# A change to a kernel

A Trainium2 kernel in raw Bass. Each change is traced through the code before it is run; then its result is given, and at the end why.

## The inputs

From the reference program:

~~~python
D_MODEL = 2048
BATCH = 1
SEQ = 256
DEPTH = 1
DEC_BATCH = 8
DEC_SEQ = 8
PAST_LEN = 2048
PAGE_SIZE = 128
HEAD_DIM = 128
CONV_WIDTH = (D_MODEL * 3) // 8
POOL_WIDTH = D_MODEL // 4
CHUNK_WIDTH = D_MODEL - CONV_WIDTH - POOL_WIDTH
CONV_K = 3
CHUNK = 128
N_CHUNK_HEADS = CHUNK_WIDTH // HEAD_DIM
POOL_WINDOWS = (2, 4, 8, 16)
N_POOL_GROUPS = len(POOL_WINDOWS)
POOL_GROUP_DIM = POOL_WIDTH // N_POOL_GROUPS
POOL_BUF = max(POOL_WINDOWS) - 1
IN_WIDTH = 3 * CONV_WIDTH + 2 * CHUNK_WIDTH + POOL_WIDTH
N_EXPERT_GROUPS = 4
EXPERTS_PER_GROUP = 4
N_EXPERTS = N_EXPERT_GROUPS * EXPERTS_PER_GROUP
TOP_K_EXPERT = 2
D_EXPERT = D_MODEL // 4
ALPHA = (2 * DEPTH) ** 0.25
BETA = (8 * DEPTH) ** -0.25
LN_EPS = 1e-5
kernel_name = "hybrid_conv_chunkmlp_pool_hmoe_step"
_drawn_inputs = setup_inputs
def setup_inputs(seed: int = 0) -> dict:
    key = jax.random.key(seed)
    ks = jax.random.split(key, 26)
    f = jnp.float32
    nrm = lambda k, s: jax.random.normal(k, s, f)
    return {
        "x_prompt": nrm(ks[0], (BATCH, SEQ, D_MODEL)),
        "x_sample": nrm(ks[1], (DEC_BATCH, DEC_SEQ, D_MODEL)),
        "state_conv": nrm(ks[2], (DEPTH, DEC_BATCH, CONV_K - 1, CONV_WIDTH)),
        "state_pool": nrm(ks[3], (DEPTH, DEC_BATCH, POOL_BUF, POOL_WIDTH)),
        "w_in": nrm(ks[4], (DEPTH, D_MODEL, IN_WIDTH)) * D_MODEL ** -0.5,
        "conv_w": nrm(ks[5], (DEPTH, CONV_K, CONV_WIDTH)) * CONV_K ** -0.5,
        "sgu_ln_g": 1.0 + 0.1 * nrm(ks[6], (DEPTH, CHUNK_WIDTH)),
        "sgu_ln_b": 0.01 * nrm(ks[7], (DEPTH, CHUNK_WIDTH)),
        "sgu_w": nrm(ks[8], (DEPTH, N_CHUNK_HEADS, CHUNK, CHUNK)) * CHUNK ** -0.5,
        "sgu_b": 1.0 + 0.1 * nrm(ks[9], (DEPTH, N_CHUNK_HEADS, CHUNK)),
        "pool_w": nrm(ks[10], (DEPTH, N_POOL_GROUPS, POOL_GROUP_DIM, POOL_GROUP_DIM)) * POOL_GROUP_DIM ** -0.5,
        "pool_scale": 1.0 + 0.1 * nrm(ks[11], (DEPTH, POOL_WIDTH)),
        "w_out": nrm(ks[12], (DEPTH, D_MODEL, D_MODEL)) * (D_MODEL ** -0.5 * BETA),
        "ln1_g": 1.0 + 0.1 * nrm(ks[13], (DEPTH, D_MODEL)),
        "ln1_b": 0.01 * nrm(ks[14], (DEPTH, D_MODEL)),
        "router_group_w": nrm(ks[15], (DEPTH, D_MODEL, N_EXPERT_GROUPS)) * D_MODEL ** -0.5,
        "router_group_b": 0.01 * nrm(ks[16], (DEPTH, N_EXPERT_GROUPS)),
        "router_expert_w": nrm(ks[17], (DEPTH, D_MODEL, N_EXPERTS)) * D_MODEL ** -0.5,
        "router_expert_b": 0.01 * nrm(ks[18], (DEPTH, N_EXPERTS)),
        "expert_w_gate": nrm(ks[19], (DEPTH, N_EXPERTS, D_MODEL, D_EXPERT)) * D_MODEL ** -0.5,
        "expert_w_up": nrm(ks[20], (DEPTH, N_EXPERTS, D_MODEL, D_EXPERT)) * D_MODEL ** -0.5,
        "expert_w_down": nrm(ks[21], (DEPTH, N_EXPERTS, D_EXPERT, D_MODEL)) * (D_EXPERT ** -0.5 * BETA),
        "ln2_g": 1.0 + 0.1 * nrm(ks[22], (DEPTH, D_MODEL)),
        "ln2_b": 0.01 * nrm(ks[23], (DEPTH, D_MODEL)),
    }
def setup_inputs(seed=0):
    import zlib
    import numpy as np
    out = dict(_drawn_inputs(seed))
    spreads = {}
    factors = {'sgu_ln_b': 5.804,
     'ln1_b': 3.563,
     'router_group_b': 8.0,
     'router_expert_b': 14.886,
     'ln2_b': 5.779}
    for name, (base, spread) in spreads.items():
        noise = np.random.default_rng([zlib.crc32(name.encode()), seed]).standard_normal(out[name].shape)
        drawn = base * np.exp(spread * noise) if base else spread * noise
        out[name] = __import__('jax').numpy.asarray(drawn.astype(out[name].dtype))
    for name, factor in factors.items():
        out[name] = (out[name] * factor).astype(out[name].dtype)
    return out
~~~

## The kernel

This version passes the check below. Parts that the changes do not touch are left out, as marked.

~~~python
import concourse.bass as bass
from concourse import mybir
FP32 = mybir.dt.float32
F32R = mybir.dt.float32r
INT32 = mybir.dt.int32
ALU = mybir.AluOpType
ACT = mybir.ActivationFunctionType
AXX = mybir.AxisListType.X
P = 128
ALPHA = 2 ** 0.25
EPS = 1e-5
class Tally:
    def __init__(self, sem):
        self.sem, self.value, self.base, self.per = sem, 0, 0, None
    def inc(self, instruction):
        instruction.then_inc(self.sem, 1)
        self.value = self.value + 1
        self.base += 1
        return self.value
    def enter(self, turn, per):
        self.start, self.per = self.base, per
        self.value = self.base + turn * per
    def leave(self, turns):
        assert self.base - self.start == self.per, (self.base - self.start, self.per)
        self.base = self.value = self.start + self.per * turns
def hybrid_trunk_kernel(nc, x_prompt, x_sample, state_conv, state_pool, w_in, conv_w, sgu_ln_g,
# ... lines 27 to 30 left out
    D = x_prompt.shape[2]
    SEQ = x_prompt.shape[1]
    NB, NT = x_sample.shape[0:2]
    NTOK = SEQ + NB * NT
    TILES = [(0, P), (P, P), (SEQ, NTOK - SEQ)]
    KT = D // P
    CONV = state_conv.shape[3]
    POOL = state_pool.shape[3]
    CHW = D - CONV - POOL
    CT, HT, PT = CONV // P, CHW // P, POOL // P
# ... lines 41 to 45 left out
    GW = 2 * P
    CK = 8
    CH = CK * GW
    RING = 3
    G_P, G_V, G_U, G_H, G_C, G_B, G_O = 0, 2, 5, 8, 11, 14, 17
    G_END = G_O + D // GW
    CHUNKS1 = 2 * G_END
    TB0 = 6
# ... lines 54 to 57 left out
    USE = {name: n for n, name in enumerate(uses)}
    USE_O = len(uses)
    C = 64
    HD = D // 2
    HK = KT // 2
# ... lines 63 to 72 left out
    KB = 1024
    base = (nc.sbuf_base + 63) // 64 * 64
    def at(name, offset, shape, dt=FP32):
        return nc.alloc_sbuf_tensor_at(name, shape, dt, offset=base + offset, align_bytes=4)
    RAW0 = 0
    RING_HI = RAW0 + 24 * KB
# ... lines 79 to 81 left out
    XA = T0 + 24 * KB
    XT_B = KT * NTOK * 4
    YT_HI0, YT_LO0 = XA + 2 * XT_B, XA + 3 * XT_B
    MISC = XA + 4 * XT_B + 6 * KB
    raw = [at(f"raw{s}", RAW0 + s * 8 * KB, [P, CH]) for s in range(3)]
    slot_at = [EARLY0, EARLY0 + 16 * KB, T0 + 32 * KB, T0, T0 + 16 * KB, RAW0 + 16 * KB, RAW0 + 32 * KB,
               YT_HI0 + 22 * KB, TOK0, RAW0, XA + 24 * KB]
    gu_w = [at(f"gu_w{s}", slot_at[s], [P, 2, CH]) for s in range(FIRST)]
    down_w = [at(f"down_w{s}", slot_at[s], [P, 2, D]) for s in range(FIRST)]
    aln_g = at("aln_g", RAW0, [P, D])
    aln_b = at("aln_b", RAW0 + 8 * KB, [P, D])
    xg = [at("xg0", MISC - 8 * KB, [P, D]), at("xg1", TOK0 + 16 * KB, [P, D])]
    w_hi = [at(f"w_hi{s}", RING_HI + s * 8 * KB, [P, CH], F32R) for s in range(RING)]
    w_lo = [at(f"w_lo{s}", RAW0 + s * 8 * KB, [P, CH], F32R) for s in range(RING)]
# ... lines 96 to 103 stand in the diff
    zext = at("zext", T0, [P, CT, ZW])
    convt = at("convt", T0 + CT * ZW * 4, [P, CT, NTOK])
    PX0 = T0 + CT * ZW * 4 + CT * ROW
    pext = at("pext", PX0, [P, PT, PW])
# ... lines 108 to 120 left out
    spool_nat = at("spool_nat", YT_HI0 + 12 * ROW, [NB * PBUF, POOL])
    poolw = at("poolw", YT_HI0 + 12 * ROW + POOL * 4, [P, PT, P])
    vT = at("vT", YT_HI0 + 6 * ROW, [P, HT, NTOK])
    pdiff = at("pdiff", YT_LO0, [P, PT, NTOK])
    pnew = at("pnew", YT_LO0 + 4 * ROW, [P, PT, NB * NT])
    mixu = at("mixu", YT_LO0, [P, HT, NTOK])
    sg_g = at("sg_g", YT_LO0 + 6 * ROW, [P, CHW])
    sg_b = at("sg_b", YT_LO0 + 6 * ROW + CHW * 4, [P, CHW])
    z_out = at("z_out", PX0, [2 + 2 * NB, CONV])
# ... lines 130 to 136 stand in the diff
    ln_lo = at("ln_lo", LATE + 14 * KB, [16, 512], F32R)
    ln_hi = at("ln_hi", LATE + 12 * KB, [16, 512], F32R)
    tmp = at("tmp", MISC, [P, PT, NTOK])
    CO = MISC + PT * ROW
    ident = at("ident", CO, [P, P])
    before = at("before", CO + 512, [P, P])
# ... lines 143 to 147 left out
    vmv = at("vmv", CO + 2352, [P, 3, 2])
# ... lines 149 to 152 left out
    xstats = at("xstats", MISC, [P, 3, 8, 6])
# ... lines 154 to 224 left out
    ps = nc.alloc_psum_tensor("ps", [P, 8, 512], FP32)
    S = nc.alloc_semaphore
    act_step = S("act_step")
    raw_full = [S(f"raw_full{s}") for s in range(3)]
    unit_full = [S(f"unit_full{s}") for s in range(FIRST)]
    ring_used = S("ring_used")
    hi_ready, lo_ready = S("hi_ready"), S("lo_ready")
    first_half = S("first_half")
    w_used = S("w_used")
# ... lines 234 to 239 left out
    tb_full = [S(f"tb_full{b}") for b in range(2)]
    tb_free = [S(f"tb_free{b}") for b in range(2)]
    x_full, xhi_ready, xlo_ready = S("x_full"), S("xhi_ready"), S("xlo_ready")
    pair_free = [S(f"pair_free{k}") for k in range(3)]
    dve_step = S("dve_step")
    yhi_ready, ylo_ready = S("yhi_ready"), S("ylo_ready")
    diff_ready, z_ready = S("diff_ready"), S("z_ready")
# ... lines 247 to 252 stand in the diff
    gb_nat_in = S("gb_nat_in")
    rw_ready, sums_ready, both_made = S("rw_ready"), S("sums_ready"), S("both_made")
    norm_ready = S("norm_ready")
    zT_full, zT_ready = S("zT_full"), S("zT_ready")
# ... lines 257 to 284 left out
    def tb(n):
        return n % 2, n // 2 + 1
    def wait_read(eng, *names):
        for name in names:
            b, full = tb(USE[name])
            eng.wait_ge(tb_free[b], full)
    def wait_group_read(eng, g):
        eng.wait_ge(pair_free[g % 3], g // 3 + 1)
    win_v = w_in[0].rearrange("(p t) n -> p t n", t=KT)
# ... lines 294 to 300 stand in the diff
    def small_inputs(sp):
        sp.dma_start(par_nat[0:3 * CT, :], conv_w[0].rearrange("k (j p) -> (k j) p", p=P))\
           .then_inc(par_in, 16)
        sp.dma_start(par_nat[3 * CT:3 * CT + PT, :], pool_scale[0].rearrange("(j p) -> j p", p=P))\
# ... lines 305 to 338 left out
    def sp_program(sp):
        def load_x(i):
            m = TILES[i][1]
            sp.dma_start(tok[0:m, i, :], x_tiles[i]).then_inc(x_in[i], 16)
# ... lines 343 to 345 left out
        for c in range(2 * G_O):
            if c == 3:
                small_inputs(sp)
            if c >= RING:
                sp.wait_ge(w_used, c - RING + 1)
            g, h = c // 2, c % 2
            col = COL_P + GW * g if g < G_V else COL_V - CONV * ((g - G_V) // 3) + GW * ((g - G_V) % 3)
            sp.dma_start(raw[c % 3][:, :].rearrange("p (t n) -> p t n", t=CK),
                         win_v[:, CK * h:CK * h + CK, col:col + GW]).then_inc(raw_full[c % 3], 16)
            if c in (12, 16, 20, 24):
                load_half(sp, (c - 12) // 8, (c - 12) // 4 % 2)
# ... lines 357 to 365 stand in the diff
                if o == 6:
                    sp.wait_ge(ylo_ready, 7)
                    sp.wait_ge(small_out, 16 * (4 + NB))
                load_half(sp, 2 + (o - 4) // 2, o % 2)
    def pool_program(pool):
        pool.memset(ident[:, :], 0.0).then_inc(pool_const, 1)
# ... lines 372 to 383 left out
        pool.affine_select(out=ws_nat[:, :, :], in_=ws_nat[:, :, :], compare_op=ALU.is_ge, fill=0.0,
                           base=0, pattern=[[0, HT], [-1, P]], channel_multiplier=1)\
            .then_inc(pool_const, 1)
# ... lines 387 to 400 stand in the diff
            wl = w_lo[k][:, :].rearrange("p (t n) -> p t n", t=CK)
            for t in range(CK):
                kt = CK * halves[n] + t
                for f in range(2):
                    out = ps[:, 2 * pair + f, 0:NTOK]
                    col = slice(P * f, P * (f + 1))
                    pe.matmul(out, wh[:, t, col], hi[:, kt, :], start=(n == 0 and t == 0), stop=False)
                    pe.matmul(out, wh[:, t, col], lo[:, kt, :], start=False, stop=False)
                    last = pe.matmul(out, wl[:, t, col], hi[:, kt, :], start=False,
                                     stop=(n == 1 and t == CK - 1))
                if t == CK - 1:
                    last.then_inc(w_used, 1)
                if between:
                    between(CK * n + t)
    def first_products(pe):
        hi, lo = xT_hi, xT_lo
        pe.wait_ge(xlo_ready, 12)
        for n in range(2):
            wh = w_hi[n][:, :].rearrange("p (t n) -> p t n", t=CK)
            wl = w_lo[n][:, :].rearrange("p (t n) -> p t n", t=CK)
# ... lines 421 to 424 left out
            for t in range(CK):
# ... lines 426 to 428 left out
                for f in range(2):
                    out, col = ps[:, f, 0:NTOK], slice(P * f, P * (f + 1))
                    pe.matmul(out, wh[:, t, col], hi[:, kt, :], start=(n == 0 and t == 0), stop=False)
                    pe.matmul(out, wh[:, t, col], lo[:, kt, :], start=False, stop=False)
            pe.wait_ge(lo_ready, n + 1)
            for t in range(CK):
                kt = CK * n + t
                for f in range(2):
                    out, col = ps[:, f, 0:NTOK], slice(P * f, P * (f + 1))
                    last = pe.matmul(out, wl[:, t, col], hi[:, kt, :], start=False,
                                     stop=(n == 1 and t == CK - 1))
            last.then_inc(w_used, 1)
    def pe_mixer(pe):
        def bank_of(n, add=0):
            b, full = tb(n)
            if n >= 2:
                pe.wait_ge(tb_free[b], full - 1 + add)
            return b, ps[:, TB0 + b, :]
        pe.wait_ge(pool_const, 6)
        for i, (t0, m) in enumerate(TILES):
            pe.wait_ge(x_in[i], 16)
            for q in range(4):
                n = 4 * i + q
                if n >= 8:
                    pe.wait_ge(xlo_ready, n - 7)
                for t in range(4):
# ... lines 455 to 461 stand in the diff
        b, bank = bank_of(USE["par"])
        n = 3 * CT + PT
        pe.transpose(bank[:, 0:n], par_nat[:, :], ident[0:n, 0:n]).then_inc(tb_full[b], 1)
        pe.wait_ge(state_in, 32)
        b, bank = bank_of(USE["spool"])
        for j in range(PT):
            last = pe.transpose(bank[:, P * j:P * j + NB * PBUF], spool_nat[:, P * j:P * (j + 1)],
                                ident[0:NB * PBUF, 0:NB * PBUF])
        last.then_inc(tb_full[b], 1)
        b, bank = bank_of(USE["sconv"])
# ... lines 472 to 474 left out
        last.then_inc(tb_full[b], 1)
        group_products(pe, 2, X, (0, 1))
        pe.wait_ge(diff_ready, 1)
        for j in range(PT):
            b, bank = bank_of(USE[f"pool{j}"])
            pe.matmul(bank[:, 0:NTOK], poolw[:, j, :], pdiff[:, j, :], start=True, stop=True)\
              .then_inc(tb_full[b], 1)
        b, bank = bank_of(USE["pout0"])
# ... lines 483 to 485 left out
        last.then_inc(tb_full[b], 1)
        b, bank = bank_of(USE["pout1"])
        for j in range(PT):
            last = pe.transpose(bank[0:64, P * j:P * (j + 1)], pnew[:, j, :], ident[:, :])
        last.then_inc(tb_full[b], 1)
        group_products(pe, 3, X, (0, 1))
        pe.wait_ge(pool_const, 11)
        for n, heads in enumerate((range(0, 4), range(4, HT))):
# ... lines 494 to 496 left out
            last.then_inc(tb_full[b], 1)
        b, bank = bank_of(USE["wsb"])
        for h in range(HT):
            last = pe.transpose(bank[0:64, 64 * h:64 * (h + 1)], wsb_nat[:, h, :], ident[0:64, 0:64])
        last.then_inc(tb_full[b], 1)
# ... lines 502 to 504 left out
        for i, (t0, m) in enumerate(TILES):
            for q, heads in enumerate((range(0, 4), range(4, HT))):
# ... lines 507 to 510 left out
                last.then_inc(tb_full[b], 1)
        group_products(pe, 6, X, (0, 1))
        def mix_head(h):
# ... lines 514 to 517 left out
            pe.matmul(bank[:, SEQ:NTOK], vtok[0:64, 2, head], wsbT[:, h, :], start=True, stop=True)\
              .then_inc(tb_full[b], 1)
# ... lines 520 to 524 left out
        group_products(pe, 7, X, (0, 1), between=heads_between)
        with pe.Fori(0, 3) as s:
            for i in range(3):
                group_products(pe, G_H + i, X, (0, 1), s, 3)
        pe.wait_ge(z_ready, 1)
        for n, tiles in enumerate((range(0, 4), range(4, CT))):
            b, bank = bank_of(USE[f"z{n}"])
            for j in tiles:
# ... lines 533 to 563 stand in the diff
        if c >= RING:
            act.wait_ge(w_used, c - RING + 1 + turn * per)
        act.activation(w_hi[k][:, :], raw[k][:, :], ACT.Copy).then_inc(hi_ready, 1)
    def split_lo(dve, c, turn=0, per=0):
        k = c % 3
        if c == 0:
            dve.wait_ge(first_half, 1)
        dve.wait_ge(hi_ready, c + 1 + turn * per)
# ... lines 572 to 580 stand in the diff
        def copy_use(name, out, in_of):
            b, full = tb(USE[name])
            act.wait_ge(tb_full[b], full)
            act.activation(out, in_of(ps[:, TB0 + b, :]), ACT.Copy).then_inc(tb_free[b], 1)
        def copy_group(g, out):
            pair = g % 3
            act.wait_ge(w_used, 2 * g + 2)
# ... lines 588 to 594 stand in the diff
                act.wait_ge(x_full, n + 1)
                act.activation(xT_hi[:, 4 * q:4 * q + 4, t0:t0 + m],
                               ps[:, n % 8, :].rearrange("p (t c) -> p t c", t=4)[:, :, 0:m],
                               ACT.Copy).then_inc(xhi_ready, 1)
        act.wait_ge(raw_full[0], 16)
        act.activation(w_hi[0][:, 0:CH // 2], raw[0][:, 0:CH // 2], ACT.Copy).then_inc(first_half, 1)
        act.activation(w_hi[0][:, CH // 2:CH], raw[0][:, CH // 2:CH], ACT.Copy).then_inc(hi_ready, 1)
        def sample_new(g2, width, hist):
            return g2.rearrange("p j (b t) -> p j b t", b=NB)[:, :, :, hist:hist + NT]
        for g in range(G_O + 1):
            if g > 0:
                split_hi(act, 2 * g)
            if g == 2:
                copy_use("par", parT[:, :], lambda bank: bank[:, 0:3 * CT + PT])
                for j in range(PT):
                    b, full = tb(USE["spool"])
                    act.wait_ge(tb_full[b], full)
                    out = pext[:, j, PBUF + SEQ:PW].rearrange("p (b t) -> p b t", b=NB)
                    act.activation(out[:, :, 0:PBUF],
                                   ps[:, TB0 + b, P * j:P * j + NB * PBUF].rearrange("p (b t) -> p b t", b=NB),
                                   ACT.Copy).then_inc(tb_free[b] if j == PT - 1 else act_step, 1)
# ... lines 616 to 621 left out
            if g in (1, 2):
                k = g - 1
                act.wait_ge(w_used, 2 * k + 2)
                if k == 0:
                    act.wait_ge(dve_step, 1)
                bank2 = ps[:, 2 * k:2 * k + 2, :]
# ... lines 628 to 631 left out
                for f in range(2):
# ... lines 633 to 636 left out
                    last.then_inc(pair_free[k] if f else act_step, 1)
# ... lines 638 to 678 left out
            if g == 17:
                wait_group_read(act, g - 1)
                y_hi(4, 2)
                copy_use("z0", z_out[:, 0:4 * P], lambda bank: bank[0:2 + 2 * NB, :])
                copy_use("z1", z_out[:, 4 * P:CONV], lambda bank: bank[0:2 + 2 * NB, 0:CONV - 4 * P])
                wait_read(act, "z0", "z1")
                act.dma_start(new_conv_prompt[0, 0], z_out[0:2, :]).then_inc(small_out, 16)
                act.dma_start(new_conv_sample[0].rearrange("b r c -> (b r) c"), z_out[2:2 + 2 * NB, :])\
                   .then_inc(small_out, 16)
                act.dma_start(rg_nat[:, :, :], rg_w[0].rearrange("(p t) n -> p t n", t=KT)).then_inc(rw_in, 16)
# ... lines 689 to 722 stand in the diff
        link(dve.memset(pext[:, :, :], 0.0))
        link(dve.memset(vmv[:, :, :], 1.0))
        dve.wait_ge(pool_const, 9)
        link(dve.reciprocal(rcount[:, :], rcount[:, :]))
        for i, (t0, m) in enumerate(TILES):
# ... lines 728 to 739 left out
        for g in range(G_O + 2):
            if g > 0:
                split_lo(dve, 2 * g)
            if g == 3:
                wait_read(dve, "par")
                for j in range(PT):
                    b, full = tb(USE[f"pool{j}"])
                    dve.wait_ge(tb_full[b], full)
                    dve.tensor_scalar(tmp[:, j, :], ps[:, TB0 + b, 0:NTOK],
                                      parT[:, 3 * CT + j:3 * CT + j + 1], None, ALU.mult)\
                       .then_inc(tb_free[b], 1)
# ... lines 751 to 783 left out
            if g == 6:
# ... lines 785 to 793 left out
                for i, (t0, m) in enumerate(TILES):
# ... lines 795 to 797 left out
                    dve.scalar_tensor_tensor(out=vtok[0:m, i, :], in0=vtok[0:m, i, :],
                                             scalar=vrstd[0:m, i:i + 1], in1=sg_b[0:m, :],
                                             op0=ALU.mult, op1=ALU.add).then_inc(vn_ready, 1)
            if g == 7:
                dve.wait_ge(bias_in, 16)
                for h in range(HT):
                    b, full = tb(USE[f"mix{h}"])
                    dve.wait_ge(tb_full[b], full)
# ... lines 806 to 808 left out
                    dve.tensor_tensor(new(mixu[:, h, :]), new(ps[:, TB0 + b, 0:NTOK]),
                                      sgu_bias[:, h:h + 1, 0:NT].to_broadcast([P, NB, NT]), ALU.add)\
                       .then_inc(tb_free[b], 1)
            if g in (7, 8, 9):
                k, pair = g - 7, (g - 2) % 3
                if k == 0:
                    dve.wait_ge(dve_step, steps.value)
                wait_read(dve, f"mix{2 * k}", f"mix{2 * k + 1}")
                dve.wait_ge(w_used, 2 * (g - 2) + 2)
                dve.tensor_tensor(tmp[:, 0:2, :], ps[:, 2 * pair:2 * pair + 2, 0:NTOK],
                                  mixu[:, 2 * k:2 * k + 2, :], ALU.mult).then_inc(pair_free[pair], 1)
# ... lines 820 to 827 left out
            if g in (13, 14, 15):
                k, pair = g - 13, (g - 2) % 3
                wait_group_read(dve, G_H + k)
                dve.wait_ge(w_used, 2 * (g - 2) + 2)
                two = slice(2 * k, 2 * k + 2)
# ... lines 833 to 840 left out
                last.then_inc(pair_free[pair], 1)
# ... lines 842 to 850 left out
            if g == 15:
                link(dve.tensor_copy(zlast[:, :, 0:2], zext[:, :, SEQ:SEQ + 2]))
                for r in range(2):
                    last = dve.tensor_copy(
                        zlast[:, :, 2:].rearrange("p j (b r) -> p j b r", b=NB)[:, :, :, r],
                        zext[:, :, 2 + SEQ:ZW].rearrange("p j (b t) -> p j b t", b=NB)[:, :, :, NT + r])
# ... lines 857 to 859 left out
            for k in {16: (0,), 17: (1, 2)}.get(g, ()):
                src = G_B + k
                pair = src % 3
                dve.wait_ge(w_used, 2 * src + 2)
# ... lines 864 to 897 stand in the diff
        dve.tensor_reduce(fold[:, :], ident[:, :].rearrange("p (j n) -> p n j", j=RQ)[:, 0:NR, :],
                          AXX, ALU.add).then_inc(rw_ready, 1)
        for k, to in enumerate((rw, rwb)):
            part = gb_nat[:, k, :].unsqueeze(2)
            for col, n, w in ((0, NG, rg_nat), (NG, NE, re_nat)):
                last = dve.tensor_tensor(to[:, :, col:col + n], w[:, :, :], part.to_broadcast([P, KT, n]), ALU.mult)
                if k == 0:
                    last.then_inc(rw_ready, 1)
                else:
                    steps.inc(last)
        dve.wait_ge(dve_step, steps.value)
        dve.wait_ge(rw_ready, 4)
        for k, w in enumerate((rw, rwb)):
            dve.tensor_reduce(sums[:, k, :], w[:, :, 0:NR].rearrange("p t n -> p n t"), AXX, ALU.add)\
# ... lines 912 to 922 stand in the diff
        dve.scalar_tensor_tensor(out=norm_bias[:, :], in0=vmv[:, :, 0], scalar=-1.0, in1=vrstd[:, :],
                                 op0=ALU.mult, op1=ALU.mult).then_inc(norm_ready, 1)
        dve.wait_ge(norm_ready, 1)
        return steps, link
    y_tiles = [y_prompt[0, 0:P, :], y_prompt[0, P:SEQ, :], y_sample.rearrange("b t d -> (b t) d")]
    ACC, Y, GU, MS, COUNTS, INFO = 0, 4, 6, 7, 4, 5
# ... lines 929 to 934 left out
    def sp_experts(sp):
        sp.wait_ge(w_used, CHUNKS1)
        order = [EARLY, EARLY + 1, SLOTS, EARLY + 2, SLOTS + 1, SLOTS - 1] + list(range(FIRST, len(ORDER)))
        for i in order:
# ... lines 939 to 945 stand in the diff
            if i == SLOTS + 1:
                sp.wait_ge(raw_made, 1)
            if i >= FIRST:
# ... lines 949 to 960 left out
    def pool_experts(pool):
        pool.wait_ge(ylo_ready, 7)
        for k, src in enumerate((ln1_g, ln1_b)):
            pool.dma_start(gb_nat[:, k, :], src[0].rearrange("(p t) -> p t", t=KT)).then_inc(gb_nat_in, 16)
# ... lines 965 to 972 left out
        pool.wait_ge(w_used, CHUNKS1)
        pool.memset(lgT[:, NTOK:3 * P], 0.0).then_inc(lgT_pad, 1)
# ... lines 975 to 977 left out
        def gather(g):
            pool.wait_ge(xg_zero, g % 2 + 1)
            pool.wait_ge(rows_ready, g + 1)
            pool.indirect_dma_start(
                out=xg[g % 2][:, :], out_offset=None, in_=z_dram,
                in_offset=bass.IndirectOffsetOnAxis(ap=row[g][:, 0:1], axis=0),
                bounds_check=NTOK - 1, oob_is_err=False).then_inc(gathered, 16)
        def scatter(g):
            pool.wait_ge(z_normed, g + 1)
            pool.indirect_dma_start(
                out=y_prompt[0], out_offset=bass.IndirectOffsetOnAxis(ap=row[g][:, 0:1], axis=0),
                in_=xg[g % 2][:, :], in_offset=None,
                bounds_check=SEQ - 1, oob_is_err=False).then_inc(out_done, 16)
            pool.indirect_dma_start(
                out=y_tiles[2], out_offset=bass.IndirectOffsetOnAxis(ap=sample_row[g][:, 0:1], axis=0),
                in_=xg[g % 2][:, :], in_offset=None,
                bounds_check=NTOK - SEQ - 1, oob_is_err=False).then_inc(out_done, 16)
# ... lines 995 to 998 left out
        for n, src in enumerate((ln1_g, ln1_b, ln2_g, ln2_b)):
            pool.dma_start(ln_nat[4 * n:4 * n + 4, :], src[0].rearrange("(q c) -> q c", q=4)).then_inc(ln_nat_in, 16)
        for g in range(NG):
            scatter(g)
            if g + 2 < NG:
# ... lines 1004 to 1012 stand in the diff
                if n >= 8:
                    pe.wait_ge(zT_ready, n - 7)
                for t in range(4):
                    last = pe.transpose(ps[:, n % 8, P * t:P * t + m], tok[0:m, i, 4 * q + t::KT],
                                        ident[0:m, 0:m])
# ... lines 1018 to 1046 left out
        for i, (t0, m) in enumerate(TILES):
# ... lines 1048 to 1052 left out
        for i, (t0, m) in enumerate(TILES):
# ... lines 1054 to 1056 left out
    def pe_experts(pe):
# ... lines 1058 to 1062 left out
        def fill(e, j):
# ... lines 1064 to 1070 left out
            for c in range(4):
                col = HD * (j // 2) + 4 * (j % 2) + c
# ... lines 1073 to 1145 left out
        def down(e, between=None):
# ... lines 1147 to 1149 left out
            for u in range(2):
# ... lines 1151 to 1154 left out
                for q in range(2):
                    for n in range(2):
                        f = 2 * u + n
                        for side in range(2):
                            col = HD * side + 512 * q
# ... lines 1160 to 1204 left out
    def act_router(act):
        def turn(n):
            i, q = divmod(n, 4)
            t0, m = TILES[i]
# ... lines 1209 to 1218 left out
        act.copy(lgT[:, 0:NTOK], ps[:, 5, 0:NTOK]).then_inc(lgT_ready, 1)
        act.wait_ge(gexp_in, 1)
        act.activation(expd[:, :, :], expd[:, :, :], ACT.Exp).then_inc(gexp_out, 1)
    def act_experts(act):
# ... lines 1223 to 1235 left out
        def results(e, turned):
# ... lines 1237 to 1249 left out
            else:
                act.copy(y_sb[:, :].rearrange("p (b c) -> p b c", b=2), ps[:, Y:Y + 2, :]).then_inc(y_ready, 1)
# ... lines 1252 to 1254 left out
        def copy_spread(e, j):
            n = SPREAD[e, j]
            to, col = (aln_g, aln_b, lng, lnb)[n // 2], 1024 * (n % 2)
            act.wait_ge(ln_made, n + 1)
            act.activation(to[:, col:col + 1024].rearrange("p (b c) -> p b c", b=2), ps[:, Y:Y + 2, :], ACT.Copy,
                           scale=ALPHA if n < 4 else 1.0).then_inc(ln_spread, 1)
        act.activation(one_of[:, :], ident[0:16, 0:16], ACT.Copy).then_inc(one_of_ready, 1)
        for j in range(FILLS):
            evict_fill(0, j)
        for e in range(NE):
# ... lines 1265 to 1278 left out
            if e == 2:
                act.wait_ge(ln_nat_in, 16 * 4)
                act.activation(ln_hi[:, :], ln_nat[:, :], ACT.Copy).then_inc(ln_hi_ready, 1)
# ... lines 1282 to 1286 left out
    def dve_router(dve, steps, link):
        def tt(out, a, b, op):
            link(dve.tensor_tensor(out, a, b, op))
        def rows(g):
            dve.tensor_scalar(row[g][:, :], ps[:, INFO, 0:1], BIG, None, ALU.add).then_inc(rows_ready, 1)
# ... lines 1292 to 1315 left out
        dve.scalar_tensor_tensor(out=group_of, in0=not_first[:, :, :], scalar=0.0, in1=is_most[:, :, :],
                                 op0=ALU.is_equal, op1=ALU.mult).then_inc(group_ready, 1)
# ... lines 1318 to 1321 left out
        dve.tensor_tensor(expd4, rows4, most_of[:, :].unsqueeze(2).to_broadcast([P, 3 * LG, 4]),
                          ALU.subtract).then_inc(gexp_in, 1)
# ... lines 1324 to 1329 left out
        link(dve.scalar_tensor_tensor(out=group_rank[:, :, :], in0=ranks[:, :, 0:NG], scalar=1.0,
                                      in1=group_of, op0=ALU.add, op1=ALU.mult))
# ... lines 1332 to 1343 left out
        dve.tensor_tensor(by(mask), by(chosen[:, :, :]), group_of.unsqueeze(3).to_broadcast([P, 3, NG, EG]),
                          ALU.mult).then_inc(member_ready, 1)
# ... lines 1346 to 1361 left out
        dve.wait_ge(dve_step, steps.value)
        link(dve.tensor_tensor(rest[:, :, :], count, ahead[:, :, :], ALU.subtract))
        tt(by(ahead[:, :, :]), by(ahead[:, :, :]), group_rank[:, :, :].unsqueeze(3).to_broadcast(E4), ALU.subtract)
        link(dve.scalar_tensor_tensor(out=ahead[:, :, :], in0=ahead[:, :, :], scalar=1.0, in1=rest[:, :, :],
                                      op0=ALU.add, op1=ALU.subtract))
# ... lines 1367 to 1371 left out
        dve.tensor_scalar(row_no[:, :], token[:, 0:1], BIG + 1.0, None, ALU.add).then_inc(group0_ready, 1)
        return rows
    def dve_experts(dve, steps, link, rows):
# ... lines 1375 to 1381 left out
        def pick(g):
# ... lines 1383 to 1386 left out
            dve.scalar_tensor_tensor(out=order[:, :, :], in0=slots[:, :].unsqueeze(1).to_broadcast([P, EG, P]),
                                     scalar=row_no[:, 0:1],
                                     in1=told[:, g, 1:1 + EG].unsqueeze(2).to_broadcast([P, EG, P]),
                                     op0=ALU.subtract, op1=ALU.is_equal).then_inc(order_ready, 1)
# ... lines 1391 to 1396 left out
        def normalise(g):
            x = xg[g % 2]
            dve.wait_ge(gathered, 16 * g + 16)
            for h in range(2):
                half = slice(HD * h, HD * (h + 1))
                dve.tensor_scalar(x[:, half], x[:, half], told[:, g, 1 + 2 * EG:2 + 2 * EG],
                                  told[:, g, 2 + 2 * EG:3 + 2 * EG], ALU.mult, ALU.add).then_inc(xn_ready, 1)
        def residual_rows(g):
# ... lines 1405 to 1411 left out
            else:
                dve.tensor_tensor(x[:, :], x[:, :], aln_b[:, :], ALU.add).then_inc(rows_scaled, 1)
        def finish(g):
# ... lines 1415 to 1425 left out
            else:
                dve.wait_ge(acc_full, g + 1)
                for b in range(4):
                    col = slice(512 * b, 512 * (b + 1))
# ... lines 1430 to 1482 left out
    def overflow(eng, general, first=None):
# ... lines 1484 to 1490 left out
        for i, (t0, m) in enumerate(TILES):
# ... lines 1492 to 1505 left out
        for i, (t0, m) in enumerate(TILES):
# ... lines 1507 to 1509 left out
    def pe_general(pe):
        pe.wait_ge(all_x1, 3)
        for i, (t0, m) in enumerate(TILES):
            for q in range(4):
# ... lines 1514 to 1516 left out
                for t in range(4):
                    kt = 4 * q + t
                    col = HD * (kt // HK) + kt % HK
# ... lines 1520 to 1549 left out
        for i, (t0, m) in enumerate(TILES):
# ... lines 1551 to 1565 left out
    def dve_general(dve):
        steps = Tally(all_step)
        def link(instruction):
            dve.wait_ge(all_step, steps.inc(instruction))
# ... lines 1570 to 1572 left out
        for i, (t0, m) in enumerate(TILES):
# ... lines 1574 to 1590 left out
        for i, (t0, m) in enumerate(TILES):
# ... lines 1592 to 1598 left out
        for i, (t0, m) in enumerate(TILES):
# ... lines 1600 to 1604 left out
    with nc.Block() as block:
# ... lines 1606 to 1627 left out
        def _(dve):
            steps, link = dve_mixer(dve)
            rows = dve_router(dve, steps, link)
# ... lines 1631 to 1636 left out
def kernel(**inputs):
# ... lines 1638 to 1650 left out
    depth, _, rows, conv = inputs["state_conv"].shape
# ... lines 1652 to 1660 left out
~~~

## The check

Each version is built for the chip and then run in the instruction-level simulator with its race detector on. The run must end, and the outputs must be finite and agree with the reference within bounds. A version can fail by a data race, a semaphore race, a deadlock, NaN or inf, wrong values, a read of memory that it has not written, or a refusal by the build. The simulator fills memory that was never written with NaN and refuses most reads of bytes that still belong to an earlier tile.

## Change 1, to the kernel above

~~~diff
--- before.py
+++ after.py
@@ -96,8 +96,9 @@
     tok = at("tok", TOK0, [P, 3, D])
     xT_hi = at("xT_hi", XA, [P, KT, NTOK], F32R)
     xT_lo = at("xT_lo", XA + XT_B, [P, KT, NTOK], F32R)
-    yT_hi = at("yT_hi", YT_HI0, [P, KT, NTOK], F32R)
-    yT_lo = at("yT_lo", YT_LO0, [P, KT, NTOK], F32R)
+    yT = at("yT", YT_HI0, [P, KT, 2 * NTOK], F32R)
+    PLACE = (0, 1, 2, 8, 9, 10, 3, 4, 5, 11, 12, 13, 6, 7, 14, 15)
+    LO_S, LO_P = NTOK, 2 * NTOK - SEQ
     ROW = NTOK * 4
     ZW = 2 + SEQ + NB * (2 + NT)
     PW = PBUF + SEQ + NB * (PBUF + NT)
@@ -130,7 +131,6 @@
     p_out2 = at("p_out2", T0 + 9216 + PT * P * 4, [64, PT * P])
     par_nat = at("par_nat", PX1 + CT * (2 * NB + 2 + 2 * NB) * 4, [3 * CT + PT, P])
     LATE = XA + 24 * KB
-    mixT = [at(f"mixT{s}", LATE + s * 2 * ROW, [P, 2, NTOK]) for s in range(3)]
     lng = at("lng", LATE, [P, D])
     lnb = at("lnb", LATE + 8 * KB, [P, D])
     ln_nat = at("ln_nat", LATE + 14 * KB, [16, 512])
@@ -247,6 +247,7 @@
     var_ready, std_ready, vn_ready = S("var_ready"), S("std_ready"), S("vn_ready")
     gb_in = S("gb_in")
     small_out = S("small_out")
+    rows_made, rows_summed = S("rows_made"), S("rows_summed")
     copy_out = S("copy_out")
     sp_turns = S("sp_turns")
     rw_in = S("rw_in")
@@ -294,7 +295,14 @@
     wout_v = w_out[0].rearrange("(j p) n -> p j n", p=P)
     COL_P, COL_V = 3 * CONV + 2 * CHW, 3 * CONV + CHW
     x_tiles = [x_prompt[0, 0:P, :], x_prompt[0, P:SEQ, :], x_sample.rearrange("b t d -> (b t) d")]
-    HALF_O = (1, 0)
+    QUARTERS = (2, 3, 0, 1)
+    TO = 4
+    CO_W = CH // TO
+    QO = D // CO_W
+    ROW_BANKS = ((4, 5, 6), (0, 1, 7), (2, 3, 6), (4, 5, 7))
+    def two_of(first):
+        a, b = PLACE[first], PLACE[first + 1]
+        return slice(a, b + 1, b - a)
     def wait_alone(eng, sem, value, turns):
         eng.wait_ge(sem, value)
         eng.sem_inc(turns, 1)
@@ -357,9 +365,9 @@
         for o in range(16):
             c = 2 * G_O + o
             sp.wait_ge(w_used, c - RING + 1)
-            h, col = HALF_O[o % 2], GW * (o // 2)
-            sp.dma_start(raw[c % 3][:, :].rearrange("p (t n) -> p t n", t=CK),
-                         wout_v[:, CK * h:CK * h + CK, col:col + GW]).then_inc(raw_full[c % 3], 16)
+            kq, col = QUARTERS[o % 4], CO_W * (o // 4)
+            sp.dma_start(raw[c % 3][:, :].rearrange("p (t n) -> p t n", t=TO),
+                         wout_v[:, TO * kq:TO * kq + TO, col:col + CO_W]).then_inc(raw_full[c % 3], 16)
             if 4 <= o < 10:
                 if o == 4:
                     sp.wait_ge(w_used, 2 * G_O)
@@ -387,14 +395,12 @@
         pool.affine_select(out=wsb_nat[:, :, :], in_=wsb_nat[:, :, :], compare_op=ALU.is_ge,
                            fill=0.0, base=0, pattern=[[0, HT], [-1, NB * NT]],
                            channel_multiplier=1).then_inc(pool_const, 1)
-    def group_products(pe, g, acts, halves, turn=0, turns_at=0, wait_half=None, between=None):
+    def group_products(pe, g, acts, halves, turn=0, turns_at=0, between=None):
         hi, lo = acts
         pair = g % 3
         if g >= 3:
             pe.wait_ge(pair_free[pair], g // 3 + turn * (turns_at // 3))
         for n in range(2):
-            if n and wait_half:
-                pe.wait_ge(*wait_half)
             k = (2 * g + n) % 3
             pe.wait_ge(lo_ready, 2 * g + n + 1 + turn * (2 * turns_at))
             wh = w_hi[k][:, :].rearrange("p (t n) -> p t n", t=CK)
@@ -455,7 +461,7 @@
                     last = pe.transpose(ps[:, n % 8, P * t:P * t + m], tok[0:m, i, 4 * q + t::KT],
                                         ident[0:m, 0:m])
                 last.then_inc(x_full, 1)
-        X, Y = (xT_hi, xT_lo), (yT_hi, yT_lo)
+        X = (xT_hi, xT_lo)
         first_products(pe)
         group_products(pe, 1, X, (0, 1))
         pe.wait_ge(par_in, 16 * 3)
@@ -533,31 +539,40 @@
                 last = pe.transpose(bank[0:2 + 2 * NB, P * (j % 4):P * (j % 4) + P], zlast[:, j, :],
                                     ident[:, :])
             last.then_inc(tb_full[b], 1)
-        def out_tokens(k, turn=0):
-            wait = pair_free[(G_O + k) % 3], (G_O + k) // 3 + 1 + turn
-            pe.wait_ge(*wait)
-            buf = mixT[k % 3]
-            n = USE_O + 2 * k
-            b, bank = bank_of(n, 3 * turn)
-            b2, bank2 = bank_of(n + 1, 3 * turn)
+        wait_read(pe, "z0", "z1")
+        for q in range(QO):
+            out_rows(pe, q)
+    def out_rows(pe, q):
+        if q == 0:
+            wait_group_read(pe, G_B)
+        elif q == 1:
+            wait_group_read(pe, G_B + 1)
+        elif q == 2:
+            wait_group_read(pe, G_B + 2)
+        if q >= 2:
+            pe.wait_ge(rows_summed, 3 * (q - 1))
+        for n, kq in enumerate(QUARTERS):
+            c = 2 * G_O + 4 * q + n
+            if q == 0:
+                pe.wait_ge(ylo_ready, 4 if n < 2 else 7)
+            pe.wait_ge(lo_ready, c + 1)
+            wh = w_hi[c % 3][:, :].rearrange("p (t n) -> p t n", t=TO)
+            wl = w_lo[c % 3][:, :].rearrange("p (t n) -> p t n", t=TO)
             for i in range(2):
-                for f in range(2):
-                    last = pe.transpose(bank[:, GW * i + P * f:GW * i + P * (f + 1)],
-                                        buf[:, f, P * i:P * (i + 1)], ident[:, :])
-            last.then_inc(tb_full[b], 1)
-            b, bank = b2, bank2
-            for f in range(2):
-                last = pe.transpose(bank[0:64, P * f:P * (f + 1)], buf[:, f, SEQ:NTOK], ident[:, :])
-            last.then_inc(tb_full[b], 1)
-        pe.wait_ge(ylo_ready, 4)
-        group_products(pe, G_O, Y, HALF_O, wait_half=(ylo_ready, 7))
-        with pe.Fori(0, 2) as s:
-            for i in range(3):
-                group_products(pe, G_O + 1 + i, Y, HALF_O, s, 3)
-                out_tokens(i, s)
-        group_products(pe, G_END - 1, Y, HALF_O)
-        out_tokens(6)
-        out_tokens(7)
+                out, rows = ps[:, ROW_BANKS[q][i], :], slice(P * i, P * (i + 1))
+                for t in range(TO):
+                    y = yT[:, PLACE[TO * kq + t], :]
+                    lo = slice(LO_P + P * i, LO_P + P * (i + 1))
+                    pe.matmul(out, y[:, rows], wh[:, t, :], start=(n == 0 and t == 0), stop=False)
+                    pe.matmul(out, y[:, lo], wh[:, t, :], start=False, stop=False)
+                    last = pe.matmul(out, y[:, rows], wl[:, t, :], start=False, stop=(n == 3 and t == TO - 1))
+                if n == 3:
+                    last.then_inc(rows_made, 1)
+            for t in range(TO):
+                out, both_parts = ps[:, ROW_BANKS[q][2], :], yT[:, PLACE[TO * kq + t], SEQ:LO_P]
+                pe.matmul(out, both_parts, wh[:, t, :], start=(n == 0 and t == 0), stop=False)
+                last = pe.matmul(out, both_parts, wl[:, t, :], start=False, stop=(n == 3 and t == TO - 1))
+            last.then_inc(w_used, 1)
     def split_hi(act, c, turn=0, per=0):
         k = c % 3
         act.wait_ge(raw_full[k], 16 * (c // 3 + 1) + turn * (16 * per // 3))
@@ -572,9 +587,7 @@
         dve.tensor_tensor(w_lo[k][:, :], raw[k][:, :], w_hi[k][:, :].bitcast(FP32), ALU.subtract)\
            .then_inc(lo_ready, 1)
     def store_z(eng, k, cols):
-        for n in (USE_O + 2 * (k - 1), USE_O + 2 * (k - 1) + 1):
-            b, full = tb(n)
-            eng.wait_ge(tb_free[b], full)
+        eng.wait_ge(rows_summed, 3 * k)
         for i, (t0, m) in enumerate(TILES):
             eng.dma_start(z_dram[t0:t0 + m, cols], tok[0:m, i, cols]).then_inc(z_stored, 16)
     def act_mixer(act):
@@ -588,7 +601,9 @@
             act.activation(out, ps[:, 2 * pair:2 * pair + 2, 0:NTOK], ACT.Copy)\
                .then_inc(pair_free[pair], 1)
         def y_hi(first, n):
-            act.activation(yT_hi[:, first:first + n, :], tmp[:, 0:n, :], ACT.Copy).then_inc(yhi_ready, 1)
+            for k in range(0, n, 2):
+                last = act.activation(yT[:, two_of(first + k), 0:NTOK], tmp[:, k:k + 2, :], ACT.Copy)
+            last.then_inc(yhi_ready, 1)
         for i, (t0, m) in enumerate(TILES):
             for q in range(4):
                 n = 4 * i + q
@@ -689,34 +704,25 @@
                 act.dma_start(re_nat[:, :, :], re_w[0].rearrange("(p t) n -> p t n", t=KT)).then_inc(rw_in, 16)
                 act.dma_start(rbias[:, 0:NG], rg_b[0:1, :]).then_inc(rw_in, 16)
                 act.dma_start(rbias[:, NG:NG + NE], re_b[0:1, :]).then_inc(rw_in, 16)
-        def copy_out_group(k, turn=0):
-            g = G_O + k
-            pair = g % 3
-            act.wait_ge(w_used, 2 * g + 2 + 6 * turn)
-            if k >= 3 or not isinstance(turn, int):
-                b, full = tb(USE_O + 2 * k + 1)
-                act.wait_ge(tb_full[b], full - 3 + 3 * turn)
-            act.activation(mixT[k % 3][:, :, :], ps[:, 2 * pair:2 * pair + 2, 0:NTOK], ACT.Copy)\
-               .then_inc(pair_free[pair], 1)
-        with act.Fori(0, 2) as s:
-            for i in range(3):
-                split_hi(act, 2 * (G_O + 1 + i), s, 6)
-                split_hi(act, 2 * (G_O + 1 + i) + 1, s, 6)
-                copy_out_group(i, s)
-        split_hi(act, 2 * G_END - 2)
-        split_hi(act, 2 * G_END - 1)
-        copy_out_group(6)
-        store_z(act, 6, slice(0, 6 * GW))
-        copy_out_group(7)
+        for c in range(2 * G_O + 2, CHUNKS1 - 1):
+            split_hi(act, c)
+        store_z(act, 3, slice(0, 3 * CO_W))
+        split_hi(act, CHUNKS1 - 1)
     def dve_mixer(dve):
         steps = Tally(dve_step)
         def link(instruction):
             dve.wait_ge(dve_step, steps.inc(instruction))
         def y_lo(first, n, count):
             dve.wait_ge(yhi_ready, count)
-            dve.tensor_tensor(yT_lo[:, first:first + n, :], tmp[:, 0:n, :],
-                              yT_hi[:, first:first + n, :].bitcast(FP32), ALU.subtract)\
-               .then_inc(ylo_ready, 1)
+            for k in range(0, n, 2):
+                two = two_of(first + k)
+                steps.inc(dve.tensor_tensor(yT[:, two, LO_P:2 * NTOK], tmp[:, k:k + 2, 0:SEQ],
+                                            yT[:, two, 0:SEQ].bitcast(FP32), ALU.subtract))
+                last = dve.tensor_tensor(yT[:, two, LO_S:LO_P], tmp[:, k:k + 2, SEQ:NTOK],
+                                         yT[:, two, SEQ:NTOK].bitcast(FP32), ALU.subtract)
+                if k < n - 2:
+                    steps.inc(last)
+            last.then_inc(ylo_ready, 1)
             dve.wait_ge(ylo_ready, count)
         def norm_scale():
             dve.tensor_scalar(vstd[:, :], vmv[:, :, 1], EPS, None, ALU.add).then_inc(var_ready, 1)
@@ -864,34 +870,27 @@
                 dve.tensor_tensor(tmp[:, 0:2, :], ps[:, 2 * pair:2 * pair + 2, 0:NTOK],
                                   convt[:, 2 * k:2 * k + 2, :], ALU.mult).then_inc(pair_free[pair], 1)
                 y_lo(2 * k, 2, 5 + k)
-        def residual(k, turn=0):
-            n = USE_O + 2 * k
-            col = slice(GW * k, GW * (k + 1)) if isinstance(turn, int) else \
-                bass.ds(turn * (3 * GW) + GW * k, GW)
-            b, full = tb(n)
-            dve.wait_ge(tb_full[b], full + 3 * turn)
-            dve.scalar_tensor_tensor(out=tok[:, 0:2, col], in0=tok[:, 0:2, col], scalar=ALPHA,
-                                     in1=ps[:, TB0 + b, :].rearrange("p (i c) -> p i c", i=2),
-                                     op0=ALU.mult, op1=ALU.add).then_inc(tb_free[b], 1)
-            b2, full2 = tb(n + 1)
-            dve.wait_ge(tb_full[b2], full2 + 3 * turn)
-            dve.scalar_tensor_tensor(out=tok[0:64, 2, col], in0=tok[0:64, 2, col], scalar=ALPHA,
-                                     in1=ps[0:64, TB0 + b2, 0:GW], op0=ALU.mult, op1=ALU.add)\
-               .then_inc(tb_free[b2], 1)
-            dve.wait_ge(tb_free[b], full + 3 * turn)
-            dve.wait_ge(tb_free[b2], full2 + 3 * turn)
-            kk = k if isinstance(turn, int) else 3 * turn + k
-            for i, (t0, m) in enumerate(TILES):
-                out = xstats[0:m, i, bass.ds(kk, 1), :].rearrange("p a b -> p (a b)") \
-                    if not isinstance(turn, int) else xstats[0:m, i, kk, :]
-                steps.inc(dve.bn_stats(out, tok[0:m, i, col]))
-        with dve.Fori(0, 2) as s:
-            steps.enter(s, 9)
-            for i in range(3):
-                split_lo(dve, 2 * (G_O + 2 + i), s, 6)
-                split_lo(dve, 2 * (G_O + 2 + i) + 1, s, 6)
-                residual(i, s)
-        steps.leave(2)
+        def residual(q):
+            col = slice(CO_W * q, CO_W * (q + 1))
+            for i in range(2):
+                dve.wait_ge(rows_made, 2 * q + i + 1)
+                dve.scalar_tensor_tensor(out=tok[:, i, col], in0=tok[:, i, col], scalar=ALPHA,
+                                         in1=ps[:, ROW_BANKS[q][i], :], op0=ALU.mult, op1=ALU.add)\
+                   .then_inc(rows_summed, 1)
+                dve.wait_ge(rows_summed, 3 * q + i + 1)
+                steps.inc(dve.bn_stats(xstats[:, i, q, :], tok[:, i, col]))
+            dve.wait_ge(w_used, 2 * G_O + 4 * (q + 1))
+            bank = ROW_BANKS[q][2]
+            link(dve.scalar_tensor_tensor(out=tok[0:64, 2, col], in0=tok[0:64, 2, col], scalar=ALPHA,
+                                          in1=ps[0:64, bank, :], op0=ALU.mult, op1=ALU.add))
+            dve.tensor_tensor(tok[0:64, 2, col], tok[0:64, 2, col], ps[64:128, bank, :], ALU.add)\
+               .then_inc(rows_summed, 1)
+            dve.wait_ge(rows_summed, 3 * q + 3)
+            steps.inc(dve.bn_stats(xstats[0:64, 2, q, :], tok[0:64, 2, col]))
+        for c in range(2 * G_O + 4, CHUNKS1):
+            split_lo(dve, c)
+            if c % 4 == (2 * G_O + 5) % 4 and c > 2 * G_O + 5:
+                residual((c - 2 * G_O - 5) // 4 - 1 + 0)
         dve.wait_ge(rw_in, 16 * 4)
         dve.wait_ge(gb_nat_in, 16 * 4)
         dve.memset(rw[:, :, NR:RP], 0.0).then_inc(rw_ready, 1)
@@ -912,11 +911,10 @@
                .then_inc(sums_ready, 1)
         dve.wait_ge(pool_const, 14)
         steps.inc(dve.tensor_copy(facts[:, :, :, 0], token[:, :].unsqueeze(2).to_broadcast([P, 3, NG])))
-        residual(6)
-        residual(7)
+        residual(QO - 1)
         dve.wait_ge(dve_step, steps.value)
         for i, (t0, m) in enumerate(TILES):
-            link(dve.bn_aggr(vmv[0:m, i, :], xstats[0:m, i, :, :].rearrange("p a b -> p (a b)")))
+            link(dve.bn_aggr(vmv[0:m, i, :], xstats[0:m, i, 0:QO, :].rearrange("p a b -> p (a b)")))
         norm_scale()
         dve.wait_ge(std_ready, 2)
         link(dve.reciprocal(vrstd[:, :], vrstd[:, :]))
@@ -939,7 +937,7 @@
             e, u = ORDER[i]
             s = slot(i)
             if i == SLOTS:
-                store_z(sp, 8, slice(6 * GW, 8 * GW))
+                store_z(sp, 4, slice(3 * CO_W, 4 * CO_W))
             if i == SLOTS - 1:
                 sp.wait_ge(z_stored, 16 * 6)
                 sp.wait_ge(zT_full, 12)
@@ -1004,9 +1002,7 @@
                 pool.wait_ge(out_done, 32 * (g + 1))
                 gather(g + 2)
     def pe_router(pe):
-        for n in (USE_O + 2 * 7, USE_O + 2 * 7 + 1):
-            b, full = tb(n)
-            pe.wait_ge(tb_free[b], full)
+        pe.wait_ge(rows_summed, 3 * QO)
         for i, (t0, m) in enumerate(TILES):
             for q in range(4):
                 n = 4 * i + q
~~~

### Trace

1. The hunks in order:
   - yT_hi and yT_lo become one `yT` [P,16,640], with `PLACE`, LO_S=320 and LO_P=384.
   - mixT goes.
   - Semaphores rows_made and rows_summed are new.
   - QUARTERS, TO=4, CO_W=512, QO=4, ROW_BANKS and two_of are new.
   - The w_out loads become 4 k-tiles by 512 columns.
   - group_products loses wait_half.
   - Y goes from the PE program.
   - out_tokens gives way to out_rows.
   - store_z waits on rows_summed.
   - y_hi and y_lo write pairs of places.
   - ACT's output loop becomes splits 36..48, store_z, then split 49.
   - DVE's Fori becomes a loop with residual(q).
   - bn_aggr reads 4 stats.
   - SP's store_z and the PE router wait are renumbered.

2. Layout of yT. One place is 640*4 = 2560 bytes, so 16 places are 40960 bytes, which is 2*XT_B, the old pair's span. PLACE is a permutation of 0..15.
   - Tiles 12..15 sit in places 6, 7, 14, 15, the bytes of the old hi and lo rows 12..16 (spool_nat and poolw lie under 6 and 7).
   - Tiles 6..11 sit in places 3, 4, 5, 11, 12, 13, over vT and sg_g/sg_b.
   - Tiles 0..5 sit in places 0, 1, 2, 8, 9, 10, the last three over mixu.

   Is mixu alive when the chunk tiles are written? They avoid places 8..10. Each time group has the same union of bytes as before, so only the engine writing them changes. ACT now writes high parts over sg_b, which DVE read for vtok. ACT's source tmp is produced by DVE only after the mix matmuls, which use that vtok, so the read is ordered ahead. Closed.

3. two_of slices. First=2 gives slice(2,9,6), which is places 2 and 8. First=8 gives slice(5,12,6), which is 5 and 11. First=14 gives 14 and 15. All are in bounds. In y_lo, prompt lows go to columns 384..639 (256 wide) and sample lows to 320..383 (64 wide), matching `tmp[:, k:k + 2, 0:SEQ]` and `SEQ:NTOK`. For n=4, y_hi's first activation carries no increment and the second carries yhi_ready. The Trainium skill calls the ScalarE queue strict FIFO. Whether the detector accepts the later increment for the earlier write is the only doubt here.

4. PE operands. Stationary y is [P,128] F32R and moving wh[:, t, :] is [P,512], so the output is one 512-column bank. both_parts is columns 256..383, the 64 sample highs and 64 sample lows, so 128 output partitions. Rows 64..127 hold the low products and are added in residual by `ps[64:128, bank, :]`. One input of that add is in SBUF and one is in PSUM, and the output is SBUF. wl times both_parts adds one extra lo*lo term, which is negligible. Legal, and the arithmetic is right.

5. Banks. q=0 uses 4, 5, 6, after wait_group_read(14) (pair 2) and wait_read z0, z1. q=1 uses 0, 1, 7, after group 15 (pair 0). q=2 uses 2, 3, 6, after group 16 (pair 1) and rows_summed >= 3, so bank 6 was read by q=0. q=3 uses 4, 5, 7 after rows_summed >= 6. Data waits: QUARTERS (2,3,0,1) makes the first two chunks tiles 8..15, covered by ylo_ready 4, and the rest are covered by 7. No bank conflict appears.

6. Weight ring. Chunks 34..49 are q = 0..3 with four each. SP, ACT and DVE reuse slots under w_used, and PE increments once per chunk on its last matmul. ACT had done up to 35 in its g loop, then 36..48. DVE had done up to 37, then 38..49. The old loops began at 36 and 38 as well, so the counts join up.

7. Which residuals run? The lines are:
   `for c in range(2 * G_O + 4, CHUNKS1):` gives c = 38..49, and
   `if c % 4 == (2 * G_O + 5) % 4 and c > 2 * G_O + 5:` has 39 % 4 = 3 and c > 39, so only c = 43 and 47 pass.
   `residual((c - 2 * G_O - 5) // 4 - 1 + 0)` gives 4//4 - 1 = 0 at c=43 and 8//4 - 1 = 1 at c=47.
   The next match would be c=51, past the last trip 49. After the loop there is only `residual(QO - 1)`, which is residual(3). Does anything call residual(2)? The diff's hunks show every changed line, residual(q) is a new function local to dve_mixer, and no other call appears. So residual(2) is never issued.

8. Do the early trips run? c=43: split_hi(43) needs w_used 41, which is chunk 40, the third chunk of q=1. PE reaches it without rows_summed. residual(0) then needs rows_made 1, 2 and w_used 38, all met, and rows_summed becomes 3, releasing PE's q=2. c=47: split_hi(47) needs w_used 45, chunk 44 in q=2, met. residual(1) brings rows_summed to 6 and releases q=3 at chunk 46. c=48 needs w_used 46, chunk 45, met.

9. Chunk 49. ACT executes `store_z(act, 3, slice(0, 3 * CO_W))` before `split_hi(act, CHUNKS1 - 1)`. store_z does `eng.wait_ge(rows_summed, 3 * k)`, with k=3, so 9. rows_summed stands at 6. DVE is meanwhile at split_lo(49), waiting `hi_ready` >= 50, which only ACT's split_hi(49) gives. The remaining increments come from residual(3), later on DVE's queue. That one itself waits rows_made >= 7, which needs PE's chunk 49, and PE waits lo_ready 50. So ACT waits on DVE, DVE waits on ACT, and PE waits on DVE.

10. Could another increment raise rows_summed to 9? Increments sit only inside residual: two from the i loop and one from the sample add, 3 per call. Two calls give 6. The pe_router wait of 3*QO = 12 would also fall short at 9 with three calls. The cycle is independent of schedule.

11. Remaining places. xstats[:, i, 2, :] would also never be written, which would spoil bn_aggr if it were reached. It is not reached. SP's store_z(4) waits for 12 and is stuck as well. The bank and layout accesses closed above, leaving only y_hi's unsignalled first activation as a possible earlier race report.

12. Weighing: the missing residual(2) gives a certain stall at chunk 49, with ACT at rows_summed >= 9 holding 6 and DVE at hi_ready >= 50. It comes before any output is written from this stage. A race report on y_hi is only possible, and FIFO order argues against it. The forecast is a hang.

Verdict before the run: it deadlocks (chance of passing: 3 in 100).

### Result

The version deadlocked.

~~~text
DeadlockException: Deadlock detected!
simulate(): machine quiescent with 43 timeline(s) still parked — deadlock:
  core 0 I-1003: parked on SemWait { wait: SyncWait { sync_type: semaphore, id: 149, ant_name: Some("rows_summed"), wait_mode: sem_ge_imm, wait_value: Some(9), wait_reg: None }, receive_overhead_ns: 4 }
  core 0 I-334: parked on SemWait { wait: SyncWait { sync_type: semaphore, id: 119, ant_name: Some("w_used"), wait_mode: sem_ge_imm, wait_value: Some(50), wait_reg: None }, receive_overhead_ns: 0 }
  core 0 I-3362: parked on SemWait { wait: SyncWait { sync_type: semaphore, id: 117, ant_name: Some("lo_ready"), wait_mode: sem_ge_imm, wait_value: Some(50), wait_reg: None }, receive_overhead_ns: 29 }
~~~

## Trying a fix

Steps 7 and 9 found it: residual(2) is missing, so `store_z(act, 3, ...)` parks at rows_summed 9, PE at lo_ready 50, and I-334 at w_used 50. Running residual(0), (1), (2) at c = 39, 43, 47 supplies nine increments before split_lo(49) and keeps the early store.

~~~diff
--- before.py
+++ after.py
@@ -890,6 +890,6 @@
         for c in range(2 * G_O + 4, CHUNKS1):
             split_lo(dve, c)
-            if c % 4 == (2 * G_O + 5) % 4 and c > 2 * G_O + 5:
-                residual((c - 2 * G_O - 5) // 4 - 1 + 0)
+            if c % 4 == (2 * G_O + 5) % 4:
+                residual((c - 2 * G_O - 5) // 4)
         dve.wait_ge(rw_in, 16 * 4)
         dve.wait_ge(gb_nat_in, 16 * 4)
~~~

At c = 39, 43 and 47 the residuals need w_used 38, 42 and 46; split_lo has already covered chunks 37, 41 and 45, so PE can finish them. ACT then sees 9, and residual(3) gives 12. Earlier xstats writes land on tmp, but only after ylo_ready 7, which follows its last reads. The unsignalled first activation in y_hi, or a fault in the router stage not yet reached, remains the main risk; a pass is likely. Chance of passing: 77 in 100.

The patched version passed the check.

The run confirms that all four residuals and ACT's early wait for 9 now complete, in the simulator and not on a chip. The patch cures the fault and keeps the change whole. In the patched version residual(0) comes at c = 39, not 43, only two splits behind chunk 37. The code shows another place: residual(2) after the loop, with `store_z(act, 3, ...)` moved behind `split_hi(act, CHUNKS1 - 1)` (not run).

## Why change 1 failed

The rule is from the code: a wait needs enough increments that do not depend on work queued behind it. Before the change, ACT ran both last splits ahead of `store_z(act, 6, slice(0, 6 * GW))`, and DVE's `Fori` called residual(0) to residual(5), all that store needed. A chip would be expected to hang too: the Trainium skill's page on debugging hangs lists unsatisfiable semaphore waits as a cause (not run).

The trace in hindsight. The trace's forecast was right. Step 7 found the missing residual(2), and step 9 turned it into the stall.

Step 11 is false in "SP's store_z(4) waits for 12 and is stuck as well": `sp_experts` begins with `sp.wait_ge(w_used, CHUNKS1)`, so SP stops there and never reaches that wait.

Step 2 names old rows 12..16; with 16 k-tiles the rows under places 6, 7, 14 and 15 are 12..15.

Step 6, and the patch's claim that chunk 37 is already covered at c = 39, rest partly on left-out lines for the odd splits. The second fault named in step 11, `xstats[:, i, 2, :]` never written, is gone from the patched version, where residual(2) writes it. The unsignalled first activation in y_hi of step 3 stands in both versions; the simulator passed it, which by itself settles nothing for a chip.

To carry over. When a counted loop replaces pipelined turns, list every trip that passes its guard with the index it passes on, and check that the indices plus any calls after the loop cover every block, and that those due before the first wait on their total do not depend on work queued behind it.
